# A change to a kernel

A Trainium2 kernel in raw Bass. Each change is traced through the code before it is run; then its result is given, and at the end why.

## The inputs

From the reference program:

~~~python
D_MODEL = 1024
BATCH = 1
SEQ = 512
DEPTH = 2
CTX_LEN = 256
GRID_W = 64
N_POOL_GROUPS = 4
POOL_GROUP = 128
POOL_WIDTH = N_POOL_GROUPS * POOL_GROUP
POOL_WINDOWS = (2, 4, 8, 16)
GLA_HEADS = 4
GLA_DK = 64
GLA_DV = 128
GLA_KW = GLA_HEADS * GLA_DK
GLA_VW = GLA_HEADS * GLA_DV
GATE_RANK = 16
GATE_TAU = 16.0
CHUNK = 64
D_FF = 2816
N_MOD = 9
EPS = 1e-6
OFF_K = 0
OFF_V = OFF_K + GLA_KW
OFF_AF = OFF_V + GLA_VW
OFF_AB = OFF_AF + GATE_RANK
OFF_Q = OFF_AB + GATE_RANK
OFF_R = OFF_Q + GLA_KW
OFF_POOL = OFF_R + GLA_VW
OFF_GP = OFF_POOL + POOL_WIDTH
OFF_GG = OFF_GP + D_MODEL
IN_COLS = OFF_GG + D_MODEL
kernel_name = "hybrid_pool_gla_macaron_dit"
_drawn_inputs = setup_inputs
def setup_inputs(seed: int = 0) -> dict:
    key = jax.random.key(seed)
    ks = jax.random.split(key, 24)
    f32 = jnp.float32
    L = DEPTH
    def nrm(k, shape, fan):
        return jax.random.normal(k, shape, f32) * (fan ** -0.5)
    def near_one(k, shape):
        return 1.0 + 0.02 * jax.random.normal(k, shape, f32)
    def small(k, shape, s):
        return s * jax.random.normal(k, shape, f32)
    return {
        "x": jax.random.normal(ks[0], (BATCH, SEQ, D_MODEL), f32),
        "c": jax.random.normal(ks[1], (BATCH, D_MODEL), f32),
        "ctx": jax.random.normal(ks[2], (BATCH, CTX_LEN, D_MODEL), f32),
        "c_ctx": jax.random.normal(ks[3], (D_MODEL,), f32),
        "w_mod": nrm(ks[4], (L, D_MODEL, N_MOD * D_MODEL), D_MODEL),
        "b_mod": small(ks[5], (L, N_MOD * D_MODEL), 0.02),
        "norm_w": near_one(ks[6], (L, 3, D_MODEL)),
        "ffn1_up": nrm(ks[7], (L, D_MODEL, 2 * D_FF), D_MODEL),
        "ffn1_down": nrm(ks[8], (L, D_FF, D_MODEL), D_FF),
        "w_in": nrm(ks[9], (L, D_MODEL, IN_COLS), D_MODEL),
        "w_af_up": nrm(ks[10], (L, GATE_RANK, GLA_KW), GATE_RANK),
        "b_af": small(ks[11], (L, GLA_KW), 0.1),
        "w_ab_up": nrm(ks[12], (L, GATE_RANK, GLA_KW), GATE_RANK),
        "b_ab": small(ks[13], (L, GLA_KW), 0.1),
        "gla_norm_w": near_one(ks[14], (L, GLA_DV)),
        "pool_w": nrm(ks[15], (L, N_POOL_GROUPS, POOL_GROUP, POOL_GROUP), POOL_GROUP),
        "pool_scale": near_one(ks[16], (L, POOL_WIDTH)),
        "w_br_pool": nrm(ks[17], (L, POOL_WIDTH, D_MODEL), POOL_WIDTH),
        "w_br_gla": nrm(ks[18], (L, GLA_VW, D_MODEL), GLA_VW),
        "w_out": nrm(ks[19], (L, D_MODEL, D_MODEL), D_MODEL),
        "ffn2_up": nrm(ks[20], (L, D_MODEL, 2 * D_FF), D_MODEL),
        "ffn2_down": nrm(ks[21], (L, D_FF, D_MODEL), D_FF),
        "final_norm_w": near_one(ks[22], (D_MODEL,)),
    }
def setup_inputs(seed=0):
    import zlib
    import numpy as np
    out = dict(_drawn_inputs(seed))
    spreads = {}
    factors = {'b_af': 3.124, 'b_ab': 3.597, 'gla_norm_w': 8.0, 'pool_scale': 6.014, 'final_norm_w': 2.82}
    for name, (base, spread) in spreads.items():
        noise = np.random.default_rng([zlib.crc32(name.encode()), seed]).standard_normal(out[name].shape)
        drawn = base * np.exp(spread * noise) if base else spread * noise
        out[name] = __import__('jax').numpy.asarray(drawn.astype(out[name].dtype))
    for name, factor in factors.items():
        out[name] = (out[name] * factor).astype(out[name].dtype)
    return out
~~~

## The kernel

This version passes the check below. Parts that the changes do not touch are left out, as marked.

~~~python
from contextlib import ExitStack
import numpy as np
import concourse.bass as bass
from concourse import mybir
P = 128
D = 1024
SEQ = 512
CTX = 256
NT = SEQ + CTX
DEPTH = 2
GRID_W = 64
GRID_H = SEQ // GRID_W
# ... lines 13 to 33 left out
DC = D // P
# ... lines 35 to 39 left out
START_JOBS = 2 * DC // 2
HALF = NT // 2
HIDDEN = D_FF // P
# ... lines 43 to 51 stand in the diff
MOD_STEPS = 2 * DC
FAST_TERMS = 7
SQ_ADDED = DC - 2
GROUPS = 4
BLK = 32
JOB_COLS = 2 * 2 * P // BLK
# ... lines 58 to 73 left out
BOTH = ((0, SEQ), (SEQ, CTX))
# ... lines 75 to 77 left out
    return QUARTERS if (layer, ffn) in FAST else THIRDS
def make_plan():
    plan, unit, pair, job, fast_pairs, seq, flowed, numbers = [], 0, 0, START_JOBS, 0, 0, 0, []
    def add(kind, layer, pairs, ffn=0, third=0, jobs=0, units=None, parts=BOTH, ahead=None, fast=False, lead=0, flow=()):
        nonlocal unit, pair, job, fast_pairs, seq, flowed
        slabs, first = [], flowed
        for n in flow:
            n = min(n, DC * FLOW_JOBS * ([*FAST].index((layer, ffn)) + 1) - flowed)
            slabs.append(range(flowed, flowed + n))
            flowed += n
        done = range(first // DC, flowed // DC)
        units = 2 * pairs if units is None else units
        plan.append(dict(kind=kind, layer=layer, ffn=ffn, third=third, unit=unit, pair=pair, parts=parts, ahead=ahead,
                         pairs=pairs, units=units, job=job - lead, lead=lead, jobs=jobs, seq=seq, flow=slabs, done=done, fast=fast, first_fast=fast_pairs))
        unit, pair, job, seq = unit + units, pair + pairs, job + jobs, seq + jobs
        plan[-1]["turn"] = job
        numbers.extend(range(job, job + len(done)))
        job += len(done)
        fast_pairs += pairs if fast else 0
    def add_ffn(layer, ffn, jobs):
        end = layer == DEPTH - 1 and ffn == 1
# ... lines 99 to 109 stand in the diff
            if ffn == 1:
                add("proj", layer, 6, units=17)
                add("gates", layer, 2 * DC, parts=parts_of("gates", layer), jobs=len(GATES_SPOTS[layer]) // 2)
                add("out", layer, DC // 2, parts=parts_of("out", layer),
                    ahead=BOTH if layer < DEPTH - 1 else LATENT_HALVES)
            add_ffn(layer, ffn, FFN_JOBS[layer, ffn])
# ... lines 116 to 138 left out
def gla_slot(l, kind, pr=0, i=0):
    lead, chain, out = (5, (1.3, 1.8), 1.5) if l < DEPTH - 1 else (8, (1.6, 2), 2)
# ... lines 141 to 152 left out
def parts_of(kind, layer, what=None):
# ... lines 154 to 158 left out
def build(nc, t):
    plan, flow_number = make_plan()
# ... lines 161 to 193 left out
    lay = Layout()
# ... lines 195 to 203 left out
    lay = Layout()
# ... lines 205 to 212 left out
    lay = Layout()
# ... lines 214 to 216 left out
    lay = Layout()
# ... lines 218 to 224 left out
    lay = Layout()
# ... lines 226 to 232 left out
    lay = Layout()
    lay.skip(96, "pad_mod_down")
    modraw_down = lay("modraw_down", [P, 2, DC // 2, 2 * P])
# ... lines 236 to 238 left out
    macc_flow = lay("macc_flow", [P, 2, 2 * P])
    flow_last = lay("flow_last", [P, 2 * P])
    mred_flow = lay("mred_flow", [P, FLOW_JOBS, JOB_COLS])
    lay.done()
    lay = Layout()
    lay.skip(96, "pad_plain")
    lay("pad_plain2", [P, 5 * 256 + 128])
    stmp_plain = lay("stmp_plain", [P, NT])
# ... lines 247 to 253 stand in the diff
    macc_gates = lay("macc_gates", [P, 2, 2 * P])
    mred_gates = lay("mred_gates", [P, 1, len(GATES_SPOTS[0]) // 2, JOB_COLS])
    lay.done()
    lay = Layout()
# ... lines 258 to 261 left out
    lay = Layout()
# ... lines 263 to 272 left out
    mtmp_fast = lay("mtmp_fast", [P, NT])
    lay.done()
    lay = Layout()
    lay.skip(96, "pad_sums")
    ssum = lay("ssum", [P, 2, DC // 2, P])
    lay.done()
    lay = Layout()
# ... lines 280 to 282 left out
    lay = Layout()
# ... lines 284 to 298 left out
    lay = Layout()
# ... lines 300 to 310 left out
    lay = Layout()
# ... lines 312 to 316 left out
    lay = Layout()
# ... lines 318 to 320 left out
    lay = Layout()
# ... lines 322 to 333 left out
    w_loaded = [sem(f"w_loaded{i}") for i in range(4)]
    hi_split = sem("hi_split")
    lo_split = sem("lo_split")
    w_used = sem("w_used")
# ... lines 338 to 340 left out
    m_ready = sem("m_ready")
# ... lines 342 to 358 left out
    mod_step = sem("mod_step")
    mod_sum = sem("mod_sum")
    mod_turned = sem("mod_turned")
    mod_reduced = sem("mod_reduced")
    flow_loaded = [sem(f"flow_loaded{i}") for i in range(RING)]
    flow_step = sem("flow_step")
    flow_turned = sem("flow_turned")
    flow_reduced = sem("flow_reduced")
# ... lines 367 to 433 left out
    term_sum = sem("term_sum")
    term_hi = sem("term_hi")
    term_lo = sem("term_lo")
    term_done = sem("term_done")
# ... lines 438 to 456 left out
    def segments(ph):
        if ph is plan[-1]:
            return [(a, a + 1, False) for a in range(ph["pairs"] // 2)]
        if ph["fast"]:
            return []
        if ph["kind"] == "gates":
            return [(0, DC, False)]
        if ph["kind"] == "down" and is_fast(ph) and not ph["ahead"]:
# ... lines 465 to 473 stand in the diff
    def first_mod_columns(g, part):
        return first_mod[:, g - 1, part] if g else first_mod0[:, part]
# ... lines 476 to 506 left out
    def norm_parts(nxt):
        before = plan[plan.index(nxt) - 1] if nxt is not plan[0] else nxt
        return before["ahead"] or phase_parts(nxt)
    def tail_slots(ph, s):
        unit = ph["unit"] + DC // 2 + s
# ... lines 512 to 515 left out
    def seq_of(ph, job):
        return job - ph["job"] - ph["lead"] + ph["seq"]
    def ring_at(f):
        return (flow_first[:, 0], flow_first[:, 1], flow_last[:])[f % RING]
    def halves_at(ph, i, h, place, jobs):
        if ph["kind"] == "gates":
            spots = GATES_SPOTS[ph["layer"]]
            if (i, 2 * h + place) not in spots:
# ... lines 524 to 531 stand in the diff
        return wraw[:, (ph["unit"] + 2 + n) % 4, DC // 2:DC].rearrange("p k n -> p (k n)")
    def slabs(ph):
        return 4 if ph["kind"] == "gates" else 2
# ... lines 535 to 538 left out
    def slab_count(ph, job, s):
        before = sum(p["jobs"] * slabs(p) // 2 for p in plan[:plan.index(ph)])
# ... lines 541 to 556 left out
    def m_base(l, ffn, third=0):
        return HIDDEN * (2 * l + ffn) + DC * (l + ffn) + sum(n for _, n in groups_of(l, ffn)[:third])
# ... lines 559 to 582 left out
    def makes_t(ph):
        return ph["kind"] == "down" and FAST.get((ph["layer"], ph["ffn"])) == ph["third"] + 1
    def fast_ffn(ph):
        return [*FAST].index((ph["layer"], ph["ffn"])) + 1
    def fast_pairs(ph):
        return range(ph["pairs"] if ph["fast"] else 0)
    def fast_at(ph, j):
        return ph["first_fast"] + j, ph["unit"] + 2 * j, ph["pair"] + j
# ... lines 591 to 603 left out
    def last_sum(unit0):
        return wsum[:, 1 - unit0 % 2, DC // 2:DC]
    def raw_quarter(unit, part, of=wraw):
        return of[:, unit % 4, DC // 2 * part:DC // 2 * (part + 1)]
    def fast_raw_at(first, unit, r):
        return (raw_quarter(unit, 0), ssum[:, 1], ssum[:, 0], raw_quarter(unit + 1, 0), last_sum(first),
                raw_quarter(unit + 1, 1), raw_quarter(unit, 1))[r]
# ... lines 611 to 616 stand in the diff
        top, bottom = (hhi, hlo, k, k), (hhi, hlo, DC // 2 + k, DC // 2 + k)
        ttop, tbottom = (thi_top, tlo, k, k), (thi_bottom, tlo, k, DC // 2 + k)
        (hi, lo, a, b), t0 = ((top, 0), (ttop, 0), (ttop, HALF), (tbottom, HALF), (bottom, HALF), (tbottom, 0),
                              (bottom, 0))[r]
        return hi[:, a * NT + t0:a * NT + t0 + HALF], lo[:, b * NT + t0:b * NT + t0 + HALF]
    def fast_blocks(top, bottom):
        v, w = top.rearrange("p (k n) -> p k n", n=NT), bottom.rearrange("p (k n) -> p k n", n=NT)
# ... lines 624 to 631 left out
        unit = ph["unit"] + 1
# ... lines 633 to 637 left out
    def jobs_pending(ph):
        before = plan[plan.index(ph) - 1] if ph is not plan[0] else ph
# ... lines 640 to 647 left out
    def proj_tensor(pe, l, u0, p0, unit_products, first_pair, inside):
        unit = u0
        for n, units in enumerate(proj_pairs()):
# ... lines 651 to 656 left out
            for s, (what, _, _, _) in enumerate(units):
                outs = [(pt, pair_ps(pair % 2, s, pt)) for pt in parts_of("proj", l, what)]
                mm = unit_products(unit, unit % 2, DC, hhi, hlo, outs, None)
                mm.then_inc(w_used, 1)
# ... lines 661 to 696 left out
    def fill_tensor(pe, l, u0, p0, unit_products):
# ... lines 698 to 703 left out
        for j, (what, _, _, _) in enumerate(fill_units()):
# ... lines 705 to 711 left out
            mm.then_inc(w_used, 1)
# ... lines 713 to 840 left out
    def w_load_count(unit, slot4):
        return 4 * unit + (16 - 4 * slot4)
    def proj_scalar(act, steps, l, u0, p0, split_hi):
        unit = 0
# ... lines 845 to 879 left out
    def gla_scalar(act, steps, l, u0, p0, split_hi):
# ... lines 881 to 883 left out
        def fill_to(slot):
            nonlocal done
            while done < FILL and SLOTS * (done + 1) + 1 <= slot:
# ... lines 887 to 889 left out
                what, _, _, idx = fill[j]
# ... lines 891 to 930 left out
        unit = u0 + AHEAD + 1
# ... lines 932 to 981 left out
        unit = 0
# ... lines 983 to 1100 left out
        unit = u0 + AHEAD + 1
# ... lines 1102 to 1164 left out
    with ctx:
        block = ctx.enter_context(nc.Block())
        @block.sync
        def _(sp):
            wm = [t["w_mod"][l].rearrange("(c p) n -> p c n", p=P) for l in range(DEPTH)]
            def load_slab(ph, job, s):
                layer = ((job if isinstance(job, int) else ph["job"]) >= MODJ) * 1
                n, j = slabs(ph), seq_of(ph, job)
                if isinstance(job, int) and job == START_JOBS:
                    sp.wait_ge(mod_done, START_JOBS)
                elif (ph["kind"] == "gates" or ph["kind"] == "down" and is_fast(ph)) and s == 1:
                    sp.wait_ge(mod_reduced, j)
                else:
                    sp.wait_ge(mod_step, MOD_STEPS * j + MOD_STEPS // n * (s - 1))
                sp.dma_start(slab_at(ph, s), wm[layer][:, DC // n * s:DC // n * (s + 1),
                                                       ds((job - layer * MODJ) * 2 * P, 2 * P)]
                             ).then_inc(mod_loaded[s % 2], 16)
            def load_mod(ph, job):
                if ph["kind"] == "down" and is_fast(ph):
                    sp.wait_ge(m_ready, m_base(ph["layer"], ph["ffn"], ph["third"] + 1))
                else:
# ... lines 1186 to 1203 stand in the diff
                                              w_in[:, :, OFF_GP + s * D + i * P:OFF_GP + s * D + (i + 1) * P], DC)
                branch = lambda i, s: load_unit(u0 + 4 * i + 2 + s, (u0 + 2 + s) % 4, w_branch[s][:, :, columns(i)], 4)
                def slabs_of(i, place):
                    for h, p in (divmod(place, 2),):
                        for job, half in halves_at(ph, i, h, p, None):
                            for s in (2 * half, 2 * half + 1):
                                load_slab(ph, job, s)
# ... lines 1211 to 1221 left out
            def load_unit(unit, slot, src, k, cols=P):
                if isinstance(unit, int) and fast_unit(unit - 4):
                    sp.wait_ge(w_used, unit - 3)
                else:
                    at_least(sp, lo_split, unit - 3)
                sp.dma_start(wraw[:, slot, 0:k, 0:cols], src).then_inc(w_loaded[slot], 16)
            def load_low(unit, slot, src):
                at_least(sp, lo_split, unit - 3)
                for c in range(3):
                    sp.dma_start(wraw[:, slot, :, c * LOW:(c + 1) * LOW], src
                                 ).then_inc(w_loaded[slot] if c == 2 else low_loaded, 16)
            for l in range(DEPTH):
                for name, row in (("b_mod", ROW_BMOD), ("norm_w", ROW_NORM), ("b_af", ROW_BAF),
# ... lines 1235 to 1238 left out
                    sp.dma_start(vrow[row:row + src.shape[0], l, :], src).then_inc(s_rows, 16)
            sp.dma_start(vrow[ROW_X1:ROW_X1 + DC, 0, :], t["c"][0].rearrange("(r q) -> r q", q=P)).then_inc(s_rows, 16)
            sp.dma_start(vrow[ROW_X2:ROW_X2 + DC, 0, :], t["c_ctx"].rearrange("(r q) -> r q", q=P)).then_inc(s_rows, 16)
            sp.dma_start(vrow[ROW_X1:ROW_X1 + DC, 1, :], t["final_norm_w"].rearrange("(r q) -> r q", q=P)).then_inc(s_rows, 16)
# ... lines 1243 to 1250 left out
            for ph in plan:
                l, kind, u0, j0 = ph["layer"], ph["kind"], ph["unit"], ph["job"]
                f0, fk = groups_of(l, ph["ffn"])[ph["third"]]
                up = t["ffn1_up" if ph["ffn"] == 0 else "ffn2_up"][l].rearrange("(c p) n -> p c n", p=P)
# ... lines 1255 to 1259 left out
                if kind == "proj":
# ... lines 1261 to 1268 left out
                    for odd in h_ready:
                        sp.wait_ge(odd, DC * (3 * l + 2))
                    sp.dma_start(reset[:], t["const_reset"].partition_broadcast(P)).then_inc(s_mix, 16)
                    sp.dma_start(recs[:], t["const_pool"].partition_broadcast(P)).then_inc(s_mix, 16)
                    sp.wait_ge(set_up, 2 + l)
                    for r in range(0, 3 * LOW, LOW):
                        sp.dma_start(wup[r:r + RANK, 0, :], t["w_af_up"][l]).then_inc(s_mix, 16)
                        sp.dma_start(wup[r + RANK:r + LOW, 1, :], t["w_ab_up"][l]).then_inc(s_mix, 16)
# ... lines 1277 to 1283 left out
                for a, b, jobs in segments(ph):
                    def body(i, jobs=jobs):
                        for h in range(2):
                            for s in range(2):
# ... lines 1288 to 1291 left out
                                if kind == "up":
                                    src, k = up[:, :, ds((f0 + 2 * i + h) * P + s * D_FF, P)], DC
                                elif kind == "down":
                                    src, k = down[:, f0:f0 + fk, ds((4 * i + 2 * h + s) * P, P)], fk
                                else:
                                    src, k = w_out[:, :, ds((4 * i + 2 * h + s) * P, P)], DC
# ... lines 1298 to 1311 stand in the diff
                        sp.dma_start(w_row[:], t["final_norm_w"].partition_broadcast(P)).then_inc(w_row_loaded, 16)
                for j in fast_pairs(ph):
                    for s in range(2):
                        load_unit(u0 + 2 * j + s, (u0 + 2 * j + s) % 4,
                                  up[:, :, s * D_FF + (f0 + j) * P:s * D_FF + (f0 + j + 1) * P], DC)
                    load_flow(ph, j)
# ... lines 1318 to 1324 left out
            for b in range(XBLK):
                sp.wait_ge(out_row[b % 2], b // 2 + 1)
                sp.dma_start(t["out"][0, b * P:(b + 1) * P, :], orow[:, b, :]).then_inc(stored, 16)
            sp.wait_ge(stored, 16 * XBLK)
        @block.tensor
        def _(pe):
# ... lines 1331 to 1353 left out
            def first_pair(unit, buf, parts, a, inside=lambda n_pt, k: None):
# ... lines 1355 to 1370 left out
                for n_pt, k, units in steps_of():
# ... lines 1372 to 1388 left out
                    for s in units:
                        mm = products(s, ((whi, hlo),))
                        if n_pt == len(parts) - 1 and k == DC - 1:
                            mm.then_inc(w_used, 1)
# ... lines 1393 to 1495 left out
            def second_half(n_ph):
                if n_ph == 0:
                    return first_inside
                def inside(n_pt, k):
                    before = plan[n_ph - 1]
# ... lines 1501 to 1509 left out
            def products_ahead(ph, s, part, kk):
# ... lines 1511 to 1514 left out
                first = part is ph["ahead"][0]
# ... lines 1516 to 1575 left out
            for n_ph, ph in enumerate(plan):
# ... lines 1577 to 1585 left out
                for a, b, jobs in segments(ph):
                    def body(i, jobs=jobs):
                        for h in range(2):
# ... lines 1589 to 1597 left out
                            for s in range(2):
# ... lines 1599 to 1602 left out
                                first = h == 0 and s == 0
# ... lines 1604 to 1635 left out
        def _(act):
# ... lines 1637 to 1642 left out
            def split_hi_ahead(ph, s):
                unit = ph["unit"] + DC // 2 + s
                hi, _, slot = tail_slots(ph, s)
# ... lines 1646 to 1715 left out
            def fast_hi(ph, j, r):
                q, unit, _ = fast_at(ph, j)
                first = ph["unit"]
# ... lines 1719 to 1734 left out
            def fast_scalar(ph):
# ... lines 1736 to 1741 left out
                def m_hi(j):
                    _, _, p = fast_at(ph, j)
# ... lines 1744 to 1746 left out
                for j in fast_pairs(ph):
                    q, unit, p = fast_at(ph, j)
                    more = j + 1 < ph["pairs"]
# ... lines 1750 to 1777 left out
            def norm_chunk(ph, i):
                nxt, which = following(ph)
# ... lines 1780 to 1817 left out
            for n_ph, ph in enumerate(plan):
# ... lines 1819 to 1825 left out
                for a, b, jobs in segments(ph):
                    def body(i, jobs=jobs):
                        for h in range(2):
# ... lines 1829 to 1832 left out
                            fast = fast_next(ph, i, h)
# ... lines 1834 to 1855 left out
                            elif kind == "gates" and h == 0:
                                act.wait_ge(w_used, unit + 2)
# ... lines 1858 to 1898 left out
        def _(dve):
# ... lines 1900 to 1909 left out
            def mod_add(ph, job, half):
                n, per = seq_of(ph, job), DC // slabs(ph)
                acc, _ = mod_work(ph)
# ... lines 1913 to 1927 left out
            def mod_reduce(ph, job):
                acc, turn = mod_work(ph)
                n = seq_of(ph, job)
                dve.wait_ge(mod_step, MOD_STEPS * (n + 1))
                nc.vector.transpose(turn, acc[:].rearrange("p c n -> p (c n)")).then_inc(mod_turned, 1)
# ... lines 1933 to 1935 left out
                nc.vector.tensor_reduce(red[:].rearrange("p a j n -> p (a j n)")[:, ds(at, JOB_COLS)],
                                        turn.rearrange("p (j n) -> p j n", n=BLK),
                                        mybir.AxisListType.X, ALU.add).then_inc(mod_reduced, 1)
            def flow(ph, n, which):
                for f in [*ph["flow"][n]][which] if ph["flow"] else ():
                    k = f % DC
                    dve.wait_ge(flow_loaded[f % RING], 16 * (f // RING + 1))
                    for c in range(2):
                        if k == 0:
                            ins = nc.vector.tensor_scalar(macc_flow[:, c, :], ring_at(f), cond[:, c * DC:c * DC + 1],
                                                          None, ALU.mult)
                        else:
                            dve.wait_ge(flow_step, 2 * f - 1 + c)
                            ins = nc.vector.scalar_tensor_tensor(
# ... lines 1950 to 1962 stand in the diff
                sums = sums_ps(ph).rearrange("p (j c h) -> p j c h", c=2, h=2)
                for layer in range(DEPTH):
# ... lines 1965 to 1992 left out
            def amplitudes(l, which):
                dve.wait_ge(mod_done, mod_needed(l, 3 * which + 2))
# ... lines 1995 to 2010 left out
            def rest(i, a, l, which, parts, tmp):
# ... lines 2012 to 2015 left out
                nc.vector.scalar_tensor_tensor(
                    out=hlo[:, j * NT + t0:j * NT + t0 + m], in0=tmp(i)[:, t0:t0 + m],
                    scalar=modv[:, sh:sh + 1], in1=hhi[:, j * NT + t0:j * NT + t0 + m].bitcast(F32),
                    op0=ALU.add, op1=ALU.subtract).then_inc(h_ready[0], 1)
# ... lines 2020 to 2024 left out
            def norm_chunk(ph, i):
                nxt, which = following(ph)
# ... lines 2027 to 2047 left out
            def update_ahead(ph, s, half):
                part = t0, m = ph["ahead"][half]
                n, p = DC // 2 + s, ph["pair"] + 2 + s // 2
                if half:
                    dve.wait_ge(w_used, ph["unit"] + n + 1)
# ... lines 2053 to 2055 left out
                nc.vector.scalar_tensor_tensor(
                    out=x[:, n * NT + t0:n * NT + t0 + m], in0=bank(3 * (p % 2) + s % 2, 0, m),
                    scalar=gate[:, e * DC + n:e * DC + n + 1], in1=x[:, n * NT + t0:n * NT + t0 + m],
                    op0=ALU.mult, op1=ALU.add).then_inc(pair_free if half and s % 2 else ahead_x, 1)
            def add_last_square(ph):
# ... lines 2061 to 2063 left out
                nc.vector.tensor_tensor(ssq[:, t0:t0 + c], ssq[:, t0:t0 + c], sq[:, 1, t0:t0 + c],
                                        ALU.add).then_inc(sq_used, 1)
            def tail(ph):
                nxt, which = following(ph)
# ... lines 2068 to 2096 left out
            def t_sums(ph, which):
# ... lines 2098 to 2101 left out
                for n in which:
                    out, x0, x1, op = ((s22, s12, s22, ALU.subtract), (s12, s11, s12, ALU.subtract),
                                       (s11, s22, s11, ALU.subtract), (s21, s11, s21, ALU.add))[n]
                    nc.vector.tensor_tensor(out, x0, x1, op).then_inc(t_summed, 1)
                    dve.wait_ge(t_summed, 4 * f0 + n + 1)
            def t_los(ph, which):
                for n in which:
                    dve.wait_ge(t_hi, 4 * (fast_ffn(ph) - 1) + n + 1)
                    nc.vector.tensor_tensor(
# ... lines 2111 to 2135 stand in the diff
                if r < FAST_TERMS - 1:
# ... lines 2137 to 2143 stand in the diff
                    ins.then_inc(term_lo, 1)
                else:
                    ins.then_inc(lo_split, 2)
            def fast_vector(ph):
                s0 = m_base(ph["layer"], ph["ffn"], ph["third"]) - DC * (ph["layer"] + ph["ffn"])
                m0 = m_base(ph["layer"], ph["ffn"], ph["third"])
# ... lines 2150 to 2155 left out
                def m_lo(j):
                    q = fast_at(ph, j)[0]
                    dve.wait_ge(mhi_done, m0 + j + 1)
                    nc.vector.tensor_tensor(mlo_fast[:, j * NT:(j + 1) * NT], mtmp_fast[:],
                                            mhi_fast[:, j * NT:(j + 1) * NT].bitcast(F32),
                                            ALU.subtract).then_inc(m_ready, 1)
                for j in fast_pairs(ph):
                    q, unit, p = fast_at(ph, j)
                    done = (FAST_TERMS - 1) * q
                    more = j + 1 < ph["pairs"]
                    early, late = mtmp_fast[:, 0:HALF], mtmp_fast[:, HALF:NT]
                    if j == 0:
                        fast_lo_term(ph, j, 2)
                        fast_lo_term(ph, j, 3)
                    else:
# ... lines 2171 to 2213 stand in the diff
            dve.wait_ge(s_ident, 16)
            steps.link(nc.vector.tensor_tensor(fold[:], ident[:, 0:BLK], ident[:, BLK:2 * BLK], ALU.add))
            for q in (2, 3):
                steps.link(nc.vector.tensor_tensor(fold[:], fold[:], ident[:, BLK * q:BLK * (q + 1)], ALU.add))
# ... lines 2218 to 2242 left out
            for n_ph, ph in enumerate(plan):
# ... lines 2244 to 2262 left out
                for a, b, jobs in segments(ph):
                    def body(i, jobs=jobs):
                        for h in range(2):
                            pair, buf = p0 + 2 * i + h, (p0 + h) % 2
                            unit = u0 + 4 * i + 2 * h
                            if kind == "gates" and h == 0 and isinstance(i, int) and i == 0:
                                gates_ahead_vector(dve, l, buf, lambda: split_lo(unit + 2, (u0 + 2) % 4, u0 % 2, chunks=4))
                            fast = fast_next(ph, i, h)
                            if not is_split_ahead(ph, i, h, 1):
# ... lines 2272 to 2285 stand in the diff
                                         chunks=DC if kind != "gates" or h else 4)
                            if h == 0 and isinstance(i, int) and i == 0 and jobs_pending(ph):
                                mod_finish(jobs_pending(ph))
                                if needs_gates:
                                    make_gates()
# ... lines 2291 to 2297 stand in the diff
                                if 2 * i + h in (1, 2):
                                    t_los(ph, ((0, 1), (2, 3))[2 * i + h - 1])
                            if kind == "up":
                                dve.wait_ge(silu_done, s0 + 2 * i + h + 1)
                                at_least(dve, m_ready, m0 + 2 * i + h - 1)
# ... lines 2303 to 2308 left out
                                nc.vector.tensor_tensor(m_of(ph)[1][:, ds((2 * i + h) * NT, c)], mtmp_of(ph, h)[:, 0:c],
                                                        m_of(ph)[0][:, ds((2 * i + h) * NT, c)].bitcast(F32),
                                                        ALU.subtract).then_inc(m_ready, 1)
                            elif kind in ("down", "out"):
                                if ph is plan[-1] and 2 * i + h:
                                    weigh_rows(2 * i + h - 1)
                                if ph is not plan[-1]:
                                    dve.wait_ge(w_used, unit + 2)
                                for s in range(2):
                                    n = 4 * i + 2 * h + s
                                    if ph is plan[-1]:
                                        dve.wait_ge(w_used, unit + s + 1)
# ... lines 2321 to 2331 left out
                            else:
                                dve.wait_ge(w_used, unit + 2)
# ... lines 2334 to 2340 left out
                                nc.vector.tensor_tensor(mf[:, 1, ds(i * NT, c)], mf[:, 0, ds(i * NT, c)],
                                                        mf[:, 1, ds(i * NT, c)], ALU.add).then_inc(merge_ready, 1)
                                dve.wait_ge(mhi_done, m_base_merge(l) + i + 1)
                                nc.vector.tensor_tensor(mlo[:, ds(i * NT, c)], mf[:, 1, ds(i * NT, c)],
                                                        mhi[:, ds(i * NT, c)].bitcast(F32),
                                                        ALU.subtract).then_inc(m_ready, 1)
# ... lines 2347 to 2354 left out
            nc.vector.tensor_reduce(rstd, tok[:, 0:4 * XBLK].rearrange("p (b q) -> p b q", q=4),
                                    mybir.AxisListType.X, ALU.add).then_inc(out_sum, 1)
# ... lines 2357 to 2364 left out
        def _(pool):
            steps = Steps(pool, pool_step)
            def add_squares(j, parts, squares, used):
# ... lines 2368 to 2370 left out
                nc.gpsimd.tensor_tensor(ssq[:, t0:t0 + c], ssq[:, t0:t0 + c], sq[:, j % 2, t0:t0 + c],
                                        ALU.add).then_inc(sq_used, 1)
# ... lines 2373 to 2440 left out
                    ins.then_inc(pooled, 1)
                    pool.wait_ge(pooled, 4 * l + g + 1)
# ... lines 2443 to 2450 stand in the diff
                    steps.link(nc.gpsimd.memset(att[:], 0.0))
                    pool.wait_ge(b_ready, 4 * (l + 1))
# ... lines 2453 to 2469 left out
                elif last_norm_out(ph) and ph is not plan[-1]:
                    pool.wait_ge(w_used, u0 + 2)
# ... lines 2472 to 2474 left out
                    if ph["ahead"]:
                        nxt, which = following(ph)
# ... lines 2477 to 2519 left out
~~~

## The check

Each version is built for the chip and then run in the instruction-level simulator with its race detector on. The run must end, and the outputs must be finite and agree with the reference within bounds. A version can fail by a data race, a semaphore race, a deadlock, NaN or inf, wrong values, a read of memory that it has not written, or a refusal by the build. The simulator fills memory that was never written with NaN and refuses most reads of bytes that still belong to an earlier tile. The race detector takes semaphore waits and drains, with what follows from them, as order. Queue order serves between TensorE's matmuls and transposes, except in the row-tile case below; on another engine it does not order a compute instruction's write after an earlier compute instruction's read, whatever the distance. It also counts as data races, when nothing orders them, two engines on one PSUM bank and 32-partition quadrant, reads included; two matmuls from different row tiles of one tiling mode into one bank and quadrant; and two Pool instructions in which different Q7 cores both read or both write the same 16 partitions, the cores being counted from each operand's start partition. A wait on an engine's compute instruction covers its earlier compute instructions. Most reads of SBUF or PSUM bytes last written under another tensor's name are refused, padding included.

## Change 1, to the kernel above

~~~diff
--- before.py
+++ after.py
@@ -43,9 +43,9 @@
 THIRDS = ((0, 8), (8, 8), (16, 6))
 QUARTERS = ((0, 6), (6, 6), (12, 4), (16, 6))
 FAST = {(0, 0): 1, (0, 1): 1, (1, 0): 1}
-FFN_JOBS = {(0, 0): (4, 1, 0, 3, 0, 0, 0, 0), (0, 1): (6, 1, 0, 3, 0, 0, 0, 0), (1, 0): (6, 1, 0, 3, 0, 0, 0, 0),
+FFN_JOBS = {(0, 0): (4, 0, 0, 3, 0, 0, 0, 0), (0, 1): (6, 0, 0, 3, 0, 0, 0, 0), (1, 0): (6, 0, 0, 3, 0, 0, 0, 0),
             (1, 1): (4, 0, 0, 0, 0, 0)}
-FLOW_JOBS = 5
+FLOW_JOBS = 6
 RING = 3
 GATES_SPOTS = ([(0, 2), *((i, place) for i in range(1, DC) for place in (0, 1, 2))],
                [(i, place) for i in range(1, DC - 1) for place in (0, 1)])
@@ -99,11 +99,11 @@
         parts = LATENT if end else BOTH
         groups = groups_of(layer, ffn)
         for t, (_, n) in enumerate(groups):
-            add("up", layer, n, ffn, t, jobs[2 * t], parts=parts, lead=2 if t == 0 and (layer, ffn) in ((0, 0), (1, 1)) else 0,
+            add("up", layer, n, ffn, t, jobs[2 * t], parts=parts, lead=2 if t == 0 and (layer, ffn) == (0, 0) else 0,
                 fast=t >= FAST.get((layer, ffn), len(groups)),
                 flow=(2,) * n if t >= FAST.get((layer, ffn), len(groups)) else ())
             add("down", layer, DC // 2, ffn, t, jobs[2 * t + 1], parts=parts,
-                flow=(3, 3, 3, 0) if (layer, ffn) in FAST and n < DC // 2 + 1 else (),
+                flow=((), (0, 0, 0, 2), (4, 4, 4, 2), ())[t] if (layer, ffn) in FAST else (),
                 ahead=BOTH if t == len(groups) - 1 and not end else None)
     for layer in range(DEPTH):
         for ffn in range(2):
@@ -247,7 +247,6 @@
     lay.done()
     lay = Layout()
     lay.skip(103, "pad_turned")
-    turned_flow = lay("turned_flow", [P, 4 * P])
     lay.done()
     lay = Layout()
     lay.skip(144, "pad_macc_gates")
@@ -465,9 +464,13 @@
             return [(0, ph["pairs"] // 2, False)]
         if ph["ahead"]:
             return [(0, 1, False)]
+        if spread(ph):
+            return [(0, ph["pairs"] // 2, True)]
         j0 = ph["lead"] // 2
         j = j0 + ph["jobs"] // 2
         return [(a, b, w) for a, b, w in ((0, j0, False), (j0, j, True), (j, ph["pairs"] // 2, False)) if a < b]
+    def spread(ph):
+        return ph["jobs"] and (ph["layer"], ph["ffn"]) not in FAST and ph["kind"] == "up"
     def at_least(eng, s, value):
         if not isinstance(value, int) or value > 0:
             eng.wait_ge(s, value)
@@ -524,8 +527,8 @@
                 return ()
             q = spots.index((i, 2 * h + place))
             return ((ph["job"] + q // 2, q % 2),)
-        if makes_t(ph):
-            return ((ph["job"], i),) if ph["jobs"] and h == 0 and place else ()
+        if spread(ph):
+            return ((ph["job"] + i, h),) if place else ()
         hosted = 2 * i + h < ph["jobs"] if ph["kind"] == "down" and is_fast(ph) else jobs
         return ((ph["job"] + 2 * i + h, place),) if hosted else ()
     def hole(ph, n):
@@ -611,6 +614,12 @@
     def fast_lo_at(first, unit, r):
         return (raw_quarter(unit, 0, wrest), slo[:, 1], slo[:, 0], raw_quarter(unit + 1, 0, wrest), quarter(first, 7),
                 raw_quarter(unit + 1, 1, wrest), raw_quarter(unit, 1, wrest))[r]
+    def sum_operands(first, unit, n):
+        top = raw_quarter(unit, 0), raw_quarter(unit, 1)
+        bottom = raw_quarter(unit + 1, 0), raw_quarter(unit + 1, 1)
+        s1, s2 = ssum[:, 0], ssum[:, 1]
+        return ((s1, bottom[0], bottom[1]), (s2, s1, top[0]), (bottom[0], top[0], bottom[0]),
+                (last_sum(first), s2, top[1]))[n]
     def fast_bank(p, which):
         return bank(((0, 1, 2, 6), (3, 4, 5, 7))[p % 2][which], 0, HALF)
     def fast_moving(r, k):
@@ -1186,18 +1195,19 @@
                     at_least(sp, w_used, ph["unit"])
                 for s in range(slabs(ph)):
                     load_slab(ph, job, s)
+            flow_behind = []
             def load_flow(ph, n):
-                for f in ph["flow"][n] if ph["flow"] else ():
+                for f in [f for before in flow_behind for f in before]:
                     job, k = flow_number[f // DC], f % DC
                     layer = (job >= MODJ) * 1
-                    if f == ph["flow"][0][0]:
-                        sp.wait_ge(mod_reduced, ph["seq"])
+                    for host in plan:
+                        if any(f in slabs[0:1] for slabs in host["flow"]):
+                            sp.wait_ge(mod_reduced, host["seq"] + host["jobs"])
                     if f >= RING:
                         sp.wait_ge(flow_step, 2 * (f - RING + 1))
-                    if k < 2 and f >= DC:
-                        sp.wait_ge(flow_reduced, f // DC)
                     sp.dma_start(ring_at(f), wm[layer][:, k, (job - layer * MODJ) * 2 * P:(job - layer * MODJ + 1) * 2 * P]
                                  ).then_inc(flow_loaded[f % RING], 16)
+                flow_behind[:] = [ph["flow"][n]] if ph["flow"] else []
             def load_gates(ph, w_in, w_branch):
                 u0, columns = ph["unit"], lambda i: slice(i * P, (i + 1) * P)
                 gate = lambda i, s: load_unit(u0 + 4 * i + s, (u0 + s) % 4,
@@ -1298,14 +1308,14 @@
                                 if kind == "out" and h == 1 and s == 0:
                                     sp.wait_ge(mod_reduced, ph["seq"])
                                 load_unit(unit, slot, src, k)
-                            if makes_t(ph):
-                                if ph["jobs"] and i == h == 0:
-                                    load_mod(ph, ph["job"])
+                            if isinstance(i, int):
+                                load_flow(ph, 2 * i + h)
+                            if spread(ph):
+                                sp.wait_ge(w_used, ph["unit"])
+                                load_slab(ph, ph["job"] + i, h)
                             else:
                                 for job, _ in halves_at(ph, i, h, 0, jobs):
                                     load_mod(ph, job)
-                            if isinstance(i, int):
-                                load_flow(ph, 2 * i + h)
                     repeat(sp, a, b, int(ph is plan[0] and a < 2) or unrolled(ph), body)
                     if ph is plan[-1] and a == 0:
                         sp.wait_ge(w_used, u0)
@@ -1950,13 +1960,20 @@
                                 out=macc_flow[:, c, :], in0=ring_at(f), scalar=cond[:, c * DC + k:c * DC + k + 1],
                                 in1=macc_flow[:, c, :], op0=ALU.mult, op1=ALU.add)
                         ins.then_inc(flow_step, 1)
-                    if k == DC - 1:
-                        dve.wait_ge(flow_step, 2 * (f + 1))
-                        nc.vector.transpose(turned_flow[:], macc_flow[:].rearrange("p c n -> p (c n)")
-                                            ).then_inc(flow_turned, 1)
-                        dve.wait_ge(flow_turned, f // DC + 1)
-                        nc.vector.tensor_reduce(mred_flow[:, f // DC % FLOW_JOBS], turned_flow[:].rearrange("p (j n) -> p j n", n=BLK),
-                                                mybir.AxisListType.X, ALU.add).then_inc(flow_reduced, 1)
+                    if k == DC - 1 and not ph["fast"]:
+                        dve.wait_ge(m_ready, m_base(ph["layer"], ph["ffn"], ph["third"] + 1))
+                        flow_reduce(f)
+            def flow_reduce(f):
+                turn = mtmp_fast[:, 0:4 * P]
+                dve.wait_ge(flow_step, 2 * (f + 1))
+                nc.vector.transpose(turn, macc_flow[:].rearrange("p c n -> p (c n)")).then_inc(flow_turned, 1)
+                dve.wait_ge(flow_turned, f // DC + 1)
+                nc.vector.tensor_reduce(mred_flow[:, f // DC % FLOW_JOBS], turn.rearrange("p (j n) -> p j n", n=BLK),
+                                        mybir.AxisListType.X, ALU.add).then_inc(flow_reduced, 1)
+            def flow_end(ph, j):
+                if ph["flow"][j].stop % DC == 0:
+                    dve.wait_ge(m_ready, m_base(ph["layer"], ph["ffn"], ph["third"]) + j + 1)
+                    flow_reduce(ph["flow"][j].stop - 1)
             def mod_finish(ph):
                 n0, n1 = jobs_of(ph)
                 dve.wait_ge(mod_sum, START_JOBS + batches_before(ph) + 1)
@@ -2111,25 +2128,12 @@
                         fast_blocks(tlo[:, 0:DC // 2 * NT], tlo[:, DC // 2 * NT:])[n],
                         fast_blocks(hraw[:, 0:DC // 2 * NT], hraw[:, DC // 2 * NT:])[n],
                         fast_blocks(thi_top[:], thi_bottom[:])[n].bitcast(F32), ALU.subtract).then_inc(t_lo, 1)
-            def fast_sums(ph, j, which):
-                q, unit, _ = fast_at(ph, j)
-                first = ph["unit"]
-                top = raw_quarter(unit, 0), raw_quarter(unit, 1)
-                bottom = raw_quarter(unit + 1, 0), raw_quarter(unit + 1, 1)
-                s1, s2 = ssum[:, 0], ssum[:, 1]
-                for n in which:
-                    if n == 0:
-                        for u in (unit, unit + 1):
-                            dve.wait_ge(w_loaded[u % 4], w_load_count(u, u % 4))
-                    if j == 0:
-                        dve.wait_ge(w_used, unit - (0 if n == 3 else 2))
-                    else:
-                        dve.wait_ge(term_done, (FAST_TERMS - 1) * (q - 1) + (3, 3, 3, 5)[n])
-                    if n:
-                        dve.wait_ge(term_sum, 4 * q + n)
-                    out, x0, x1 = ((s1, bottom[0], bottom[1]), (s2, s1, top[0]), (bottom[0], top[0], bottom[0]),
-                                   (last_sum(first), s2, top[1]))[n]
-                    nc.vector.tensor_tensor(out, x0, x1, ALU.add).then_inc(term_sum, 1)
+            def last_sum_ahead(ph):
+                q, unit, _ = fast_at(ph, 0)
+                dve.wait_ge(w_used, unit)
+                dve.wait_ge(term_sum, 4 * q + 3)
+                out, x0, x1 = sum_operands(ph["unit"], unit, 3)
+                nc.vector.tensor_tensor(out, x0, x1, ALU.add).then_inc(term_sum, 1)
             def fast_lo_term(ph, j, r):
                 q, unit, _ = fast_at(ph, j)
                 first = ph["unit"]
@@ -2137,7 +2141,7 @@
                     dve.wait_ge(term_hi, (FAST_TERMS - 1) * q + r + 1)
                 else:
                     dve.wait_ge(hi_split, unit + 2)
-                dve.wait_ge(term_sum, 4 * q + (3 if r == 0 else 4))
+                dve.wait_ge(term_sum, 4 * q + (3, 4, 2, 3, 4, 4, 4)[r])
                 ins = nc.vector.tensor_tensor(fast_lo_at(first, unit, r), fast_raw_at(first, unit, r),
                                               quarter(first, r).bitcast(F32), ALU.subtract)
                 if r < FAST_TERMS - 1:
@@ -2171,43 +2175,43 @@
                         m_early(j - 1)
                         fast_lo_term(ph, j, 4)
                         m_lo(j - 1)
-                    flow(ph, j, slice(0, 1))
+                        flow_end(ph, j - 1)
                     dve.wait_ge(term_done, done + 2)
                     dve.wait_ge(first_kept, q + 1)
                     steps.link(nc.vector.tensor_tensor(u2[:], fast_bank(p, 1), u2[:], ALU.add))
                     if j == 0 and jobs_pending(ph):
                         mod_finish(jobs_pending(ph))
                     fast_lo_term(ph, j, 5 if j else 4)
-                    flow(ph, j, slice(1, 2))
                     dve.wait_ge(term_done, done + 3)
+                    if j and ph["flow"][j - 1].stop % DC == 0:
+                        dve.wait_ge(flow_reduced, ph["flow"][j - 1].stop // DC)
                     nc.vector.tensor_tensor(late, fast_bank(p, 2), u2[:], ALU.add).then_inc(fifth_read, 1)
                     fast_lo_term(ph, j, 6 if j else 5)
-                    if more:
-                        fast_sums(ph, j + 1, range(3))
                     dve.wait_ge(term_done, done + 4)
                     dve.wait_ge(fifth_read, q + 1)
                     nc.vector.tensor_tensor(late, fast_bank(p, 3), late, ALU.subtract).then_inc(seventh_read, 1)
                     if j == 0:
                         fast_lo_term(ph, j, 6)
-                    if more:
-                        fast_lo_term(ph, j + 1, 0)
+                    flow(ph, j, slice(0, 1))
                     dve.wait_ge(term_done, done + 5)
                     nc.vector.tensor_tensor(stmp_fast[:], fast_bank(p, 2), u2[:], ALU.add).then_inc(late_a, 1)
                     if more:
-                        fast_sums(ph, j + 1, (3,))
-                        fast_lo_term(ph, j + 1, 1)
+                        fast_lo_term(ph, j + 1, 0)
+                    flow(ph, j, slice(1, 2))
                     dve.wait_ge(term_done, done + 6)
                     nc.vector.tensor_tensor(early, fast_bank(p, 3), u2[:], ALU.subtract).then_inc(early_b, 1)
                     dve.wait_ge(late_silu, q + 1)
                     dve.wait_ge(seventh_read, q + 1)
                     nc.vector.tensor_tensor(late, late, stmp_fast[:], ALU.mult).then_inc(late_m, 1)
                     if more:
+                        fast_lo_term(ph, j + 1, 1)
                         fast_lo_term(ph, j + 1, 2)
                         fast_lo_term(ph, j + 1, 3)
                     else:
                         split_lo(unit + 2, (unit + 2) % 4, unit % 2)
                 m_early(ph["pairs"] - 1)
                 m_lo(ph["pairs"] - 1)
+                flow_end(ph, ph["pairs"] - 1)
             dve.memset(ones[:], 1.0)
             dve.memset(condp[:], 0.0).then_inc(condp_zero, 1)
             dve.memset(eps[:], EPS).then_inc(set_up, 1)
@@ -2272,14 +2276,13 @@
                                 split_lo(unit + 1, (u0 + 2 * h + 1) % 4, (u0 + 1) % 2,
                                          chunks=4 if kind == "gates" and h else DC)
                             if fast:
-                                fast_sums(fast, 0, range(3))
                                 fast_lo_term(fast, 0, 0)
-                                fast_sums(fast, 0, (3,))
+                                last_sum_ahead(fast)
                                 fast_lo_term(fast, 0, 1)
                             for job, half in halves_at(ph, i, h, 0, jobs):
                                 mod_add(ph, job, half)
                             if isinstance(i, int) and ph["flow"]:
-                                flow(ph, 2 * i + h, slice(0, 1))
+                                flow(ph, 2 * i + h, slice(0, 2))
                             if not (isinstance(i, int) and ph is plan[-1] and 2 * i + h == ph["pairs"] - 1) \
                                     and not is_branch_ahead(ph, i, h, 2) and not fast:
                                 split_lo(unit + 2, (u0 + 2 * h + 2) % 4, u0 % 2,
@@ -2291,7 +2294,7 @@
                             for job, half in halves_at(ph, i, h, 1, jobs):
                                 mod_add(ph, job, half)
                             if isinstance(i, int) and ph["flow"]:
-                                flow(ph, 2 * i + h, slice(1, 3))
+                                flow(ph, 2 * i + h, slice(2, 4))
                             if makes_t(ph):
                                 if 2 * i + h < 2:
                                     t_sums(ph, (4 * i + 2 * h, 4 * i + 2 * h + 1))
@@ -2443,8 +2446,22 @@
             def clear_squares(n):
                 at_least(pool, var_ready, n)
                 steps.link(nc.gpsimd.memset(ssq[:], 0.0))
+            def fast_sums(ph):
+                for j in fast_pairs(ph):
+                    q, unit, _ = fast_at(ph, j)
+                    for u in (unit, unit + 1):
+                        pool.wait_ge(w_loaded[u % 4], w_load_count(u, u % 4))
+                    for n in range(4 if j else 3):
+                        if j:
+                            pool.wait_ge(term_done, (FAST_TERMS - 1) * (q - 1) + (3, 3, 3, 5)[n])
+                        else:
+                            pool.wait_ge(w_used, unit - 2)
+                        pool.wait_ge(term_sum, 4 * q + n)
+                        out, x0, x1 = sum_operands(ph["unit"], unit, n)
+                        nc.gpsimd.tensor_tensor(out, x0, x1, ALU.add).then_inc(term_sum, 1)
             odd_chunks(0, BOTH)
             for ph in plan:
+                fast_sums(ph)
                 l, kind, u0, p0 = ph["layer"], ph["kind"], ph["unit"], ph["pair"]
                 if kind == "proj":
                     pool.wait_ge(misc_ready, MISC * l + 4)
~~~

### Trace

1. Hunks in order.
 - FFN_JOBS drops the single job of each fast FFN's first down phase; FLOW_JOBS goes from 5 to 6.
 - `lead=2` stays only for (0,0). Down flow becomes `((), (0,0,0,2), (4,4,4,2), ())[t]`.
 - `turned_flow` is removed; `mred_flow` grows by 64 bytes per partition.
 - `spread` gives the (1,1) up phase one mod slab per pair.
 - `sum_operands` tables the operands of the four weight sums (wraw quarters, `ssum`, `last_sum`).
 - `load_flow` issues one call late through `flow_behind`, and its waits change.
 - SP's call of `load_flow` moves ahead of the mod loads.
 - `flow_reduce` transposes into `mtmp_fast[:, 0:512]`; `flow_end` does this in fast up phases.
 - `fast_sums` leaves DVE for Pool, except `last_sum_ahead`. The term_sum counts in `fast_lo_term` become per term.
 - DVE's fast loop and the body's flow slices are reordered.

2. Plan counts. The groups are 6, 6, 4, 6 pairs and FAST is 1. Up1 flows 12 slabs (0..11), down1 2 (12, 13), up2 8 (14..21), down2 14 (22..35), up3 12 (36..47). The total is 48 = DC * 6, so the cap never cuts. `done` gives 1, 0, 1, 2, 2 jobs, six in all. Each fast FFN loses one hosted job and gains one flowed job. The counts agree.

3. Can the late `load_flow` deadlock DVE? In up3, slabs 46 and 47 belong to j=5 and are issued at the next call, in down3 at n=0, after two `load_unit` calls. These wait `w_used` at u0-3 and u0-2, which are pair j=4's units, so nothing there needs DVE's j=5 flow. That call requires `isinstance(i, int)` in down3; `repeat` and `unrolled` are left out. In the middle of a phase, pair j+1's loads wait for pair j-1, so flow(j) is fed. No cycle shows.

4. Does `flow_reduce` overwrite live `mtmp_fast`? Slab stops that are multiples of 8 fall at up1 j=3, up2 j=0, and up3 j=1 and j=5. `flow_end(ph, j-1)` runs after `m_lo(j-1)` and waits `m_ready` at m0+j, which includes that subtraction. The next write of `late` waits `flow_reduced`, and `early` comes later on the same engine. In down2, f=23 and f=31 reduce after the wait on m_base of the following third. Slab 34 then waits flow_step 67, whose instruction was issued after that reduction, so the read is covered before up3. The following k=0 write of `macc_flow` lies behind the `flow_turned` wait. Closed on the printed lines.

5. `spread`: (1,1) up0 has 8 pairs and 4 jobs, so job+i with half h for i 0..3. Slab 0 of job j waits mod_step 16j-8 and slab 1 waits 16j, each the earlier reader of that half. The add sits at place 1. `mod_add`'s remaining lines are left out; nothing printed is wrong.

6. term_sum is now incremented by two engines. At q, Pool brings it to 4q+3, DVE waits 4q+3 and makes it 4q+4, and Pool's j=1 waits 4(q+1). Each increment is ordered by a wait, and a count can be met only one way. Is each count in `fast_lo_term` enough? r=1 reads s2 (ready at 2, waits 4), r=2 reads s1 (ready at 1, waits 2), r=3 reads bottom0 (3, 3), r=4 reads last_sum (4, 4). All are sufficient. ACT's waits in `fast_hi` are left out.

7. Pool's later trips: for j>0, s1 and s2 wait term_done 3 of the previous pair, past terms r=1 and r=2 that use them, and last_sum waits 5, past r=4. The operands are SBUF, which Pool may read. These close.

8. Pool's j=0 trip: what orders the first write of `ssum`? `ssum` sits at `lay.skip(96, "pad_sums")` with shape [P, 2, 4, 128], 4096 bytes per partition in fp32. `modraw_down` sits at `lay.skip(96, "pad_mod_down")` with shape [P, 2, 4, 256], 8192 bytes. Both start after the same skip, so `ssum` occupies exactly `modraw_down[:, 0]`, slab 0. The line of `slab_at` that picks `modraw_down` for a fast down phase is left out; the name, the two-slab shape and `load_mod`'s `m_ready` wait fit that use.

9. Which down phase both hosts mod jobs and precedes a fast up? FFN_JOBS (4, 0, 0, 3, ...) gives down1 three jobs, before up2. Let u be up2's first unit. Down1 has units u-8..u-1, and `hosted = 2 * i + h < ph["jobs"]` puts job 2 at n=2 (units u-4, u-3). DVE's order at n=2 is split_lo(u-3), mod_add(job 2, half 0), split_lo(u-2), mod_add(job 2, half 1). At n=3 come `fast_lo_term` and `last_sum_ahead`. Formerly DVE itself ran sums 0..2 at n=3, behind its own mod work.

10. Pool now writes s1 after these waits: w_loaded for u and u+1, `pool.wait_ge(w_used, unit - 2)`, and term_sum 4q.
 - Loading u waits lo_split u-3, and loading u+1 waits lo_split u-2, that is split_lo(u-3). That is issued before mod_add of job 2.
 - w_used at u-2 means PE finished unit u-3, which needs split_lo(u-3) and bank releases of earlier pairs, again before that mod_add.
 - term_sum 4q dates from up1.
 None of these implies that mod_add(job 2, half 0) has read slab 0.

11. Could SP's program order supply the missing edge? At n=2, job 2's slab loads wait mod_step and `mod_reduced` for earlier jobs only. At n=3 `load_flow` flushes n=2's empty range, so no wait occurs. The wait `mod_reduced >= host["seq"] + host["jobs"]` for f=12 comes in up2's `load_flow(ph, 0)`, after units u and u+1 are already issued. It therefore reaches Pool's j=1 loads but not j=0.

12. Could the Pool stream be held back otherwise? `fast_sums(ph)` is first in the plan loop's body, and no printed Pool work in down1 waits for mod work. The Trainium skill's architecture page says engines run in parallel and order only through semaphores, so Pool may write slab 0's bytes while DVE still reads them.

13. Weighing: counts, term_sum and the `mtmp_fast` reuse close. The move of the sums to Pool drops the order that DVE's own queue and waits gave between job 2's mod adds in down1 and up2's first sum in `ssum`. The forecast is a data race on the bytes shared by `ssum` and `modraw_down` slab 0. The doubt left is the unseen `slab_at` line.

Verdict before the run: it fails with a data race (chance of passing: 30 in 100).

### Result

The version failed with a data race.

~~~text
RaceCondition: Single-core race (core 0)
WRITE(ssum) without proper synchronization with prior op READ(modraw_down) which is DVE instruction #365, but this WRITE is only synchronized with DVE instructions through #363.
Prior Instruction I-23168 : DVE TensorScalarPtr out=[dt.float32@macc_down_set+256:[[512, 128], [1, 256]]] in=[dt.float32@modraw_down_set:[[2048, 128], [1, 256]], dt.float32@cond_set+8:[[16, 128], [1, 1]]] op0=AluOpType.mult reverse0=False op1=AluOpType.bypass reverse1=False apply_transpose=False is_tensor_scalar_addr=False is_scalar_tensor_tensor=False is_tensor_tensor_scan=False negate_second_output=False  update:S[mod_step]++1
Current Instruction I-29529 :  PL TensorTensor wait:S[term_sum]>=24 out=[dt.float32@ssum_set:[[1024, 128], [1, 512]]] in=[dt.float32@wraw_set+1024:[[4096, 128], [1, 512]], dt.float32@wraw_set+1536:[[4096, 128], [1, 512]]] op=AluOpType.add  update:S[term_sum]++1
~~~

## Trying a fix

Steps 8 to 10 found it. `wait:S[term_sum]>=24` is 4q at q=6, up2's first sum; DVE #365 is the k=0, c=1 mod add, and Pool's order ends at #363. Pool needs `mod_step` at `MOD_STEPS * ph["seq"]`, which counts every hosted add.

~~~diff
--- before.py
+++ after.py
@@ -2457,4 +2457,5 @@
                         else:
                             pool.wait_ge(w_used, unit - 2)
+                            pool.wait_ge(mod_step, MOD_STEPS * ph["seq"])
                         pool.wait_ge(term_sum, 4 * q + n)
                         out, x0, x1 = sum_operands(ph["unit"], unit, n)
~~~

In the first FFN up2 has seq 4 + 3 = 7, so Pool waits for `mod_step` 112, past both halves of job 2. DVE issues those adds at n=2, before its first wait on Pool's new sums at n=3, so no cycle shows. The filling DMA is covered through DVE's adds. The count is one that `mod_reduce` already uses. The risk left is a second fault hidden behind this one, in left-out ACT waits or the flow ring. Chance of passing: 72 in 100.

The patched version passed the check.

The run confirms the cause: with Pool waiting for `mod_step`, the race is gone (simulator only, not run on a chip). It is a cure. It orders slightly more than this race needs: a count of 112 also covers job 2's second half, whose slab lies past the bytes of `ssum`. The wait holds at each fast up phase's first pair, though FFN_JOBS hosts no job in the down phases before up1 and up3; no run tried it at up2 alone.

## Why change 1 failed

The rule is the message's, and the race detector's as the check gives it: a write after a read on another engine needs a wait that covers the read. Before the change DVE issued the sums itself, behind its own mod work and waits; those inside `mod_add` are left out. The skill's architecture page also says engines order only through semaphores, so a chip could read sums as modulation weights (not run).

The trace in hindsight. The forecast was right. Steps 8 to 10 decided it and hold. The message's read of `modraw_down` also settles step 8's doubt about the left-out `slab_at` line. Step 12 rested on the printed Pool lines alone, and step 9's placing of the old sums on the left-out `fast_next`. The closings of steps 3 to 7 fit the patched version, which differs by one wait.

To carry over. When work moves from one engine to another and its output shares bytes with another buffer under a different name, check that the new engine's waits, directly or through another engine, cover the last accesses to those bytes under the other name, for the first trip as well as the later ones.
